# A change to a kernel

A Trainium2 kernel in raw Bass. Each change is traced through the code before it is run; then its result is given, and at the end why.

## The inputs

From the reference program:

~~~python
D_MODEL = 1024
BATCH = 1
SEQ = 1024
DEPTH = 1
DEC_BATCH = 8
DEC_SEQ = 8
PAST_LEN = 8192
PAGE_SIZE = 128
CONV_DIM = D_MODEL // 2
CONV_W = 3
GLA_HEADS = 4
GLA_DK = D_MODEL // 2
GLA_DV = D_MODEL
GLA_HEAD_K = GLA_DK // GLA_HEADS
GLA_HEAD_V = GLA_DV // GLA_HEADS
GLA_GATE_RANK = 16
GLA_GATE_TAU = 16.0
GLA_CHUNK = 16
PEER_HEADS = 8
PEER_NKEYS = 128
PEER_EXPERTS = PEER_NKEYS * PEER_NKEYS
PEER_QDIM = 256
PEER_HALF = PEER_QDIM // 2
PEER_TOPK = 16
PEER_BLOCK = 128
N_MOD = 6
EPS = 1e-6
IN_SIZES = (CONV_DIM, CONV_DIM, CONV_DIM, GLA_DK, GLA_DK, GLA_DV, GLA_DV, D_MODEL, D_MODEL, GLA_GATE_RANK)
W_IN_COLS = sum(IN_SIZES)
kernel_name = "hybrid_conv_gla_peer_decoder_step"
_drawn_inputs = setup_inputs
def setup_inputs(seed: int = 0) -> dict:
    key = jax.random.key(seed)
    ks = jax.random.split(key, 26)
    def nrm(k, shape, scale):
        return jax.random.normal(k, shape, jnp.float32) * scale
    def gain(k, width):
        return 1.0 + nrm(k, (DEPTH, width), 0.05)
    return {
        'x_prompt': nrm(ks[0], (BATCH, SEQ, D_MODEL), 1.0),
        'x_sample': nrm(ks[1], (DEC_BATCH, DEC_SEQ, D_MODEL), 1.0),
        'c_prompt': nrm(ks[2], (BATCH, D_MODEL), 1.0),
        'c_sample': nrm(ks[3], (DEC_BATCH, D_MODEL), 1.0),
        'state_conv': nrm(ks[4], (DEPTH, DEC_BATCH, CONV_W - 1, CONV_DIM), 1.0),
        'state_gla': nrm(ks[5], (DEPTH, DEC_BATCH, GLA_HEADS, GLA_HEAD_K, GLA_HEAD_V), 1.0),
        'norm_mix_pre': gain(ks[6], D_MODEL),
        'norm_mix_post': gain(ks[7], D_MODEL),
        'norm_ffn_pre': gain(ks[8], D_MODEL),
        'norm_ffn_post': gain(ks[9], D_MODEL),
        'w_ada': nrm(ks[10], (DEPTH, D_MODEL, N_MOD * D_MODEL), 0.5 * D_MODEL ** -0.5),
        'b_ada': nrm(ks[11], (DEPTH, N_MOD * D_MODEL), 0.02),
        'w_in': nrm(ks[12], (DEPTH, D_MODEL, W_IN_COLS), D_MODEL ** -0.5),
        'conv_w': nrm(ks[13], (DEPTH, CONV_W, CONV_DIM), CONV_W ** -0.5),
        'conv_b': nrm(ks[14], (DEPTH, CONV_DIM), 0.02),
        'w_alpha': nrm(ks[15], (DEPTH, GLA_GATE_RANK, GLA_DK), GLA_GATE_RANK ** -0.5),
        'b_alpha': nrm(ks[16], (DEPTH, GLA_DK), 0.1),
        'gla_norm_w': gain(ks[17], GLA_DV),
        'w_proj_a': nrm(ks[18], (DEPTH, CONV_DIM, D_MODEL), CONV_DIM ** -0.5),
        'w_proj_b': nrm(ks[19], (DEPTH, GLA_DV, D_MODEL), GLA_DV ** -0.5),
        'w_out': nrm(ks[20], (DEPTH, D_MODEL, D_MODEL), D_MODEL ** -0.5),
        'peer_wq': nrm(ks[21], (DEPTH, D_MODEL, PEER_HEADS * PEER_QDIM), D_MODEL ** -0.5),
        'peer_subkeys': nrm(ks[22], (DEPTH, PEER_HEADS, 2, PEER_NKEYS, PEER_HALF), PEER_HALF ** -0.5),
        'peer_u': nrm(ks[23], (DEPTH, PEER_EXPERTS, D_MODEL), D_MODEL ** -0.5),
        'peer_v': nrm(ks[24], (DEPTH, PEER_EXPERTS, D_MODEL), PEER_HEADS ** -0.5),
    }
def setup_inputs(seed=0):
    import zlib
    import numpy as np
    out = dict(_drawn_inputs(seed))
    spreads = {}
    factors = {'norm_ffn_post': 3.907, 'conv_b': 2.772}
    for name, (base, spread) in spreads.items():
        noise = np.random.default_rng([zlib.crc32(name.encode()), seed]).standard_normal(out[name].shape)
        drawn = base * np.exp(spread * noise) if base else spread * noise
        out[name] = __import__('jax').numpy.asarray(drawn.astype(out[name].dtype))
    for name, factor in factors.items():
        out[name] = (out[name] * factor).astype(out[name].dtype)
    return out
~~~

## The kernel

This version passes the check below. Parts that the changes do not touch are left out, as marked.

~~~python
import numpy as np
import concourse.bass as bass
from concourse import mybir
from concourse.alu_op_type import AluOpType as ALU
from contextlib import ExitStack
F32 = mybir.dt.float32
F32R = mybir.dt.float32r
BF16 = mybir.dt.bfloat16
U32 = mybir.dt.uint32
ACT = mybir.ActivationFunctionType
AX = mybir.AxisListType
P = 128
D = 1024
KD = D // P
SEQ = 1024
NSEQ, LSEQ = 8, 8
T = SEQ + NSEQ * LSEQ
NC = 1 + NSEQ
NT = -(-T // P)
TAIL = T - (NT - 1) * P
# ... lines 21 to 24 left out
H, DK, DV = 4, 128, 256
# ... lines 26 to 28 left out
PH, NK, TOPK = 8, 128, 16
HK = PH * TOPK
STRIPS = ((0, 0, 1, 16), (16, 1, 4, 8), (40, 4, 16, 4))
PAIRED = 88
GR = 32
EPS = 1e-6
LOWEST = -3.0e38
ORDER = (0, 1, NT - 1) + tuple(range(2, NT - 1))
EARLY = 2 * P
LATE = EARLY + NSEQ * LSEQ
NROW = 4
GATE1, GAIN2, SHIFT2, GATE2 = range(NROW)
class Steps:
    def __init__(self, eng, sem, base=0):
        self.eng, self.sem, self.base, self.n = eng, sem, base, 0
# ... lines 44 to 49 left out
def rows(t):
    return P if t < NT - 1 else TAIL
# ... lines 52 to 74 left out
    def __init__(self, nc, name):
        self.nc, self.name, self.tensors, self.engines, self.sems = nc, name, ExitStack(), ExitStack(), []
# ... lines 77 to 84 left out
    def sb(self, name, shape, dt=F32, side="left"):
        return self.tensors.enter_context(self.nc.sbuf_tensor(f"{self.name}_{name}", shape, dt, side=side))
# ... lines 87 to 89 left out
        at = self.nc.sbuf_base - size if side == "left" else self.nc.sbuf_top
# ... lines 91 to 93 left out
    def sem(self, name):
        self.sems.append(self.nc.alloc_semaphore(f"{self.name}_{name}"))
        return self.sems[-1]
# ... lines 97 to 99 left out
    def __init__(self, nc, name, flow=None):
        super().__init__(nc, name)
        self.flow, self.cleared = flow or self, []
    def __exit__(self, *a):
        self.engines.close()
        for sem in self.flow.cleared:
            self.nc.release_semaphore(sem)
        for sem in self.sems:
# ... lines 108 to 113 left out
    def __init__(self, nc, name, flow):
        super().__init__(nc, name)
        self.sems = flow.sems
# ... lines 117 to 126 left out
def split(nc, pool, hi, lo, raw, high, low, count):
    nc.gpsimd.tensor_copy(hi, raw).then_inc(high, 1)
    pool.wait_ge(high, count)
    nc.gpsimd.tensor_tensor(lo, raw, hi.bitcast(F32), ALU.subtract).then_inc(low, 1)
def norm_roots(nc, act, s, banks, root, eps, width=D, base=0):
# ... lines 132 to 136 left out
def norm_sems(sc, tag=""):
    return {n: sc.sem(tag + n) for n in ("squared", "summed", "logged", "rooted")}
# ... lines 139 to 150 left out
        folds = sc.sb("folds", [P, NC])
        rows_mod = sc.sb("rows_mod", [P, 2, WN])
        mod = sc.sb("mod", [P, 6 * KD, NC])
        bias = sc.sb("bias", [P, 6 * KD])
        gains = sc.sb("gains", [P, 4, KD])
# ... lines 156 to 158 left out
        root = sc.sb("root", [P, T])
        tmp = sc.sb("tmp", [P, 2, T])
        gain, shift, gated = (sc.sb(n, [P, 2, KD, NC]) for n in ("gain", "shift", "gate"))
        lines = sc.sb("lines", [NC, NROW, D])
        row_mm, row_out, kept = (sc.sem(n) for n in "row_mm row_out kept".split())
        small_in, w_in = sc.sem("small_in"), [sc.sem(f"w_in{b}") for b in range(NBUF)]
        sig, silu, w_used, r_out, t_mm, mod_out, own, ready, done, high, low, rows_ready, cleared, normed, mapped, shared, folded = (sc.sem(n) for n in (
            "sig silu w_used r_out t_mm mod_out own ready done high low rows_ready cleared normed mapped shared folded").split())
        ns = norm_sems(sc)
        PS = G["PS"]
# ... lines 169 to 346 left out
        h_hi, h_lo, PS = G["h_hi"], G["h_lo"], G["PS"]
# ... lines 348 to 378 left out
        flat = soft[:].rearrange("p t d -> p (t d)")[:, 0:T]
# ... lines 380 to 383 left out
        M = {n: sc.sem(n) for n in names}
# ... lines 385 to 387 left out
        tiles = [(t, rows(t), 0 if t < NT - 1 else 1) for t in range(NT)]
# ... lines 389 to 400 left out
            def bring(i, b):
                sp.dma_start(w[:, b % 2], A["w_heads"][i, b]).then_inc(w_in[b % 2], 16)
# ... lines 403 to 592 left out
            act.sem_inc(M["rooted"], 1)
# ... lines 594 to 758 left out
BLOCKS = ((0, 3), (3, 6), (6, 9))
BT = 4
FRONT = 4
class Part:
    def __init__(self, index, first, last):
        self.index, self.tiles = index, range(first, last)
        self.rows = [rows(ORDER[u]) for u in self.tiles]
        self.at = [sum(self.rows[:i]) for i in range(len(self.rows))]
        self.n = sum(self.rows)
        self.samples = NT - 1 in ORDER[first:last]
        self.prompt = self.n - TAIL * self.samples
        self.first = col(ORDER[first])
PARTS = [Part(i, a, b) for i, (a, b) in enumerate(BLOCKS)]
class Stream:
    def __init__(self, sc, sources, raws=2, pairs=4):
        self.sources, self.raws, self.pairs = sources, raws, pairs
        self.raw = sc.sb("w", [P, raws, KD, P])
        self.hi, self.lo = sc.sb("w_hi", [P, pairs, KD, P], F32R), sc.sb("w_lo", [P, pairs, KD, P], F32R)
        self.landed = [sc.sem(f"w_in{b}") for b in range(raws)]
        self.high, self.low, self.used = sc.sem("w_high"), sc.sem("w_low"), sc.sem("w_used")
    def bring(self, sp, i):
        if i < len(self.sources):
            if i >= self.raws:
                sp.wait_ge(self.low, i - self.raws + 1)
            src = self.sources[i]
            sp.dma_start(self.raw[:, i % self.raws, 0:src.shape[1]], src).then_inc(self.landed[i % self.raws], 16)
# ... lines 785 to 797 left out
    def start(self, nc, sp=None, act=None, pool=None):
# ... lines 799 to 817 left out
class Halves:
    def __init__(self, sc, tag, chunks, n, group, source=None, twin=None, landed=None):
        self.groups, self.group, self.source = chunks // group, group, source
        self.raw, self.lo = twin or sc.twin(f"{tag}_in", [P, chunks, n])
        self.hi = sc.sb(f"{tag}_hi", [P, chunks, n], F32R)
        self.landed = landed or ([sc.sem(f"{tag}_in{g}") for g in range(self.groups)] if source else None)
        self.high, self.low = sc.sem(f"{tag}_high"), sc.sem(f"{tag}_low")
# ... lines 825 to 841 left out
class Gather:
    NUV, NZ, ND, NH, AHEAD = 10, 3, 4, 5, 4
    NIDX = 6
    def __init__(self, nc, A, G, sc):
        self.nc, self.A, self.G, self.PS = nc, A, G, G["PS"]
# ... lines 847 to 852 left out
        self.sel, self.sel_in = sc.sb("sel", [3 * GR, GR], BF16), sc.sb("sel_in", [3 * GR, GR])
        self.y = sc.sb("y", [P, D])
        names = "sel_in ready idx_set h_spread dotted summed gelled weighed v_mm y_out y_saved".split()
        self.M = {n: sc.sem(n) for n in names}
        self.uv_in = [sc.sem(f"uv_in{b}") for b in range(self.NUV)]
        self.h_in = [sc.sem(f"h_in{b}") for b in range(self.NH)]
# ... lines 859 to 864 left out
        self.before = [next(n for n, k in enumerate(self.tokens) if k[0] == u) for u in range(NT)] + [T]
        self.last_of = {g: max(n for n, k in enumerate(self.tokens) if (k[0], k[2]) == g) for g in self.groups}
        self.h_at = [max([self.before[u] - 24, 0] + ([self.last_of[self.groups[g - self.NH]] + 1] if g >= self.NH else []))
                     for g, (u, j) in enumerate(self.groups)]
        assert all(self.h_at[g] <= self.before[u] + j for g, (u, j) in enumerate(self.groups))
# ... lines 870 to 875 stand in the diff
        first = self.at[engine]
        self.at[engine] = max(first, upto)
        return range(first, upto)
    def fetch(self, pool, upto):
        for n in self.steps("pool", upto + self.AHEAD if upto else 0):
# ... lines 881 to 885 left out
            at = j * GR + c
# ... lines 887 to 890 left out
        nc, M, PS = self.nc, self.M, self.PS
# ... lines 892 to 910 left out
        nc, M, PS = self.nc, self.M, self.PS
# ... lines 912 to 924 left out
    def gelu(self, act, upto):
        nc, M = self.nc, self.M
        for n in self.steps("act", upto):
            u = self.tokens[n][0]
            if n % BT == BT - 1:
                q = n // BT
                act.wait_ge(M["summed"], q + 1)
                if q >= self.ND:
                    act.wait_ge(M["weighed"], q - self.ND + 1)
                nc.scalar.activation(self.ge[:, q % self.ND, :], self.pre[:, q % self.ND, :], ACT.Gelu_apprx_tanh).then_inc(M["gelled"], 1)
            if u and n == self.before[u] + 2:
                self.emptied(act, u - 1)
        if self.at["act"] == T and upto >= T:
            self.emptied(act, NT - 1)
# ... lines 939 to 944 left out
    def dots(self, dve, upto):
        nc, M, PS = self.nc, self.M, self.PS
        for n in self.steps("dve", upto):
            q, e = n // BT, n % BT
            s, d = n % self.NUV, (n // BT) % self.ND
            dve.wait_ge(self.uv_in[s], 16 * (n // self.NUV) + 16)
            if e == 0 and q >= self.ND:
                dve.wait_ge(M["gelled"], q - self.ND + 1)
            for f in range(2):
                dve.wait_ge(M["h_spread"], 2 * n + f + 1)
                part = self.uv[:, s, f * 512:(f + 1) * 512]
                nc.vector.tensor_tensor_reduce(part, part, PS[:, f, :], 1.0, 0.0, ALU.mult, ALU.add,
                                               self.halves[:, d, f, e:e + 1]).then_inc(M["dotted"], 1)
                if f == 0 and e == 0 and q:
                    self.weigh(dve, q - 1)
            if e == BT - 1:
                dve.wait_ge(M["dotted"], 2 * n + 2)
                nc.vector.tensor_tensor(self.pre[:, d, :], self.halves[:, d, 0, :], self.halves[:, d, 1, :],
                                        ALU.add).then_inc(M["summed"], 1)
        if self.at["dve"] == T and upto >= T:
            self.weigh(dve, T // BT - 1)
    def weigh(self, dve, q):
# ... lines 967 to 973 left out
        self.nc.vector.tensor_tensor(self.zw[:, z:z + BT, GR - 1].rearrange("p (c j) -> p c j", c=cs),
                                     self.ge[:, q % self.ND, :].rearrange("p (c j) -> p c j", c=cs), gate,
                                     ALU.mult).then_inc(self.M["weighed"], 1)
    def turn(self, sp, upto):
        nc, M, A = self.nc, self.M, self.A
        for n in self.steps("sp", upto):
            u = self.tokens[n][0]
            while self.loaded < len(self.groups) and self.h_at[self.loaded] <= n:
                g = self.loaded
                t, j = self.groups[g]
                assert t in self.ready_tiles
                if g >= self.NH:
                    sp.wait_ge(M["h_spread"], 2 * self.last_of[self.groups[g - self.NH]] + 2)
                for piece in range(3):
# ... lines 988 to 997 stand in the diff
        self.tiles = [self.room.twin(q, shape, "right") if twin else (self.room.sb(q, shape, side="right"), None)
                      for q, shape, twin in tiles]
# ... lines 1000 to 1005 stand in the diff
    def before(self):
        return self.upto(-1)
    def upto(self, j):
        return self.lo + (self.hi - self.lo) * (j + 2) // (self.steps + 1)
# ... lines 1010 to 1012 left out
def bring_h(sp, A, part, brought):
    for g in range(2):
        sp.dma_start(brought.tiles[0][0][:, 4 * g:4 * g + 4], A["h1"][part.index, :, 4 * g:4 * g + 4, 0:part.n]).then_inc(brought.sems[g], 16)
def mix_phase(nc, A, G, part, gat, w, w0, brought, taps, cbias, a_in, gates, lo, hi):
    with Phase(nc, f"mix{part.index}", G["flow"]) as sc:
        n, NP = part.n, part.prompt
        PS = G["PS"]
        h = Halves(sc, "h", KD, n, 4, twin=brought.tiles[0], landed=brought.sems)
        NJ, NCONV = 3 * CC + 2 * KD, 3 * CC
# ... lines 1022 to 1027 left out
        small_in, a_out, v_out, own, tails, kept = (sc.sem(q) for q in "small_in a_out v_out own tails kept".split())
# ... lines 1029 to 1131 left out
def merge_phase(nc, A, G, part, gat, w, w0, a_in, gates, lo, hi):
    with Phase(nc, f"merge{part.index}", G["flow"]) as sc:
        n, PS = part.n, G["PS"]
        a = Halves(sc, "a", CC, n, CC, twin=a_in)
        o = Halves(sc, "o", KD, n, 2, lambda g: A["ob"][part.index, :, g, :, 0:n])
        NJ = 2 * KD
        O_AT = (3, 4, 5, 6)
        part_out, done = sc.sem("part_out"), sc.sem("done")
# ... lines 1140 to 1172 left out
        def _(dve):
            gat.dots(dve, turns.before())
            a.make_low(nc, dve)
            for j in range(NJ):
# ... lines 1177 to 1181 left out
                nc.vector.tensor_tensor(gates[q][:, d, :], bank(j), gates[q][:, d, :], ALU.mult).then_inc(part_out, 1)
                if q:
                    dve.wait_ge(part_out, j + 1)
                    nc.vector.tensor_tensor(gates[0][:, d, :], gates[0][:, d, :], gates[1][:, d, :], ALU.add).then_inc(done, 1)
def out_phase(nc, A, G, part, gat, w, w0, merged, m_rows, brought, lo, hi):
    with Phase(nc, f"out{part.index}", G["flow"]) as sc:
        n, PS = part.n, G["PS"]
        nt, WC = len(part.tiles), 256
        x = Halves(sc, "x", KD, n, 2, twin=merged)
        m_out = sc.sem("m_out")
        block = sc.block()
        NQ = D // WC
        NJ = NQ * nt
        assert w0 % 2 == 0 and w.pairs % 2 == 0
        bank = lambda j: PS[0:part.rows[j % nt], FRONT + j % 4, 0:WC]
        turns = Turns(lo, hi, NJ)
# ... lines 1198 to 1204 stand in the diff
            for j in range(NJ):
                gat.turn(sp, turns.upto(j))
                if 0 < j <= nt:
                    i, u = j - 1, part.tiles[j - 1]
                    sp.dma_start(x[0:part.rows[i], i, :], A["x_rows"][u, 0:part.rows[i], :]).then_inc(brought.sems[1 + i], 16)
# ... lines 1210 to 1221 left out
        def _(pe):
            gat.spread(pe, turns.before())
            for j in range(NJ):
# ... lines 1225 to 1229 left out
                at = (w0 + 2 * q) % w.pairs
# ... lines 1231 to 1243 left out
        def _(act):
            gat.gelu(act, turns.before())
            x.make_high(nc, act)
            for j in range(NJ):
# ... lines 1248 to 1250 left out
                nc.scalar.activation(m_rows[0:part.rows[i], i, q * WC:(q + 1) * WC], bank(j), ACT.Copy).then_inc(m_out, 1)
# ... lines 1252 to 1255 left out
        def _(dve):
            gat.dots(dve, turns.before())
# ... lines 1258 to 1270 stand in the diff
        x2_saved = [sc.sem(f"x2_saved{i}") for i in range(nt)]
        block = sc.block()
        NJ = 4 * nt
        sample = nt - 1 if part.samples else None
        prompts = nt - part.samples
# ... lines 1276 to 1287 stand in the diff
                    sp.dma_start(A["x2"][part.tiles[i], 0:R[i], :], m_rows[0:R[i], i, :]).then_inc(x2_saved[i], 16)
        @block.gpsimd
# ... lines 1290 to 1292 left out
        def _(pe):
            def spread_row(q, b, samples):
                m = TAIL if samples else P
                which = slice(P, P + TAIL) if samples else slice(0, P)
                for e in range(2):
                    last = nc.tensor.matmul(PS[0:m, FRONT + 2 * b + e, :], pick[q * GR:q * GR + NC, which],
                                            lines[q * GR:q * GR + NC, e * 512:(e + 1) * 512], start=True, stop=True)
                last.then_inc(row_mm, 1)
            pe.wait_ge(lines_in, 64)
# ... lines 1302 to 1307 stand in the diff
                stage, i = divmod(j, nt)
                if stage == 2 and i == 0:
                    pe.wait_ge(gated, prompts)
                    spread_row(GAIN2, 0, False)
                    if part.samples:
# ... lines 1313 to 1318 stand in the diff
                        pe.wait_ge(gained, nt)
                        spread_row(SHIFT2, 1, False)
                    if i == sample:
# ... lines 1322 to 1335 left out
        def _(act):
            def roots(q, i):
                act.wait_ge(squared, q * nt + i + 1)
                nc.scalar.activation(root[0:R[i], q, i:i + 1], ss[0:R[i], q, i:i + 1], ACT.Ln, bias=G["eps"][0:R[i], 0:1],
                                     scale=1.0 / D).then_inc(logged, 1)
                act.wait_ge(logged, q * nt + i + 1)
                nc.scalar.activation(root[0:R[i], q, i:i + 1], root[0:R[i], q, i:i + 1], ACT.Exp, scale=-0.5).then_inc(rooted, 1)
            gat.gelu(act, turns.before())
            for j in range(NJ):
                gat.gelu(act, turns.upto(j))
# ... lines 1346 to 1351 stand in the diff
                        nc.scalar.activation(placed(h.hi, i, e), turned(i, e), ACT.Copy).then_inc(high, 1)
        @block.vector
        def _(dve):
# ... lines 1355 to 1358 left out
            gat.dots(dve, turns.before())
            for j in range(NJ):
                gat.dots(dve, turns.upto(j))
# ... lines 1362 to 1370 stand in the diff
                    dve.wait_ge(rooted, i + 1)
                    dve.wait_ge(row_mm, 1 + b)
                    nc.vector.scalar_tensor_tensor(out=here, in0=here, scalar=root[0:m, 0, i:i + 1], in1=row(b)[0:m, :],
                                                   op0=ALU.mult, op1=ALU.mult).then_inc(gated, 1)
                    dve.wait_ge(gated, i + 1)
                    dve.wait_ge(x_in[i], 16)
                    nc.vector.tensor_tensor(here, here, x[0:m, i, :], ALU.add).then_inc(x2_done, 1)
                    dve.wait_ge(x2_done, i + 1)
                    dve.wait_ge(squared, nt + i)
                    nc.vector.tensor_tensor_reduce(junk[0:m, :], here, here, 1.0, 0.0, ALU.mult, ALU.add,
# ... lines 1381 to 1393 stand in the diff
            lows(nt - 1)
def keys_phase(nc, A, G, part, gat, w, w0, m_rows, h, best, place, lo, hi):
    with Phase(nc, f"keys{part.index}", G["flow"]) as sc:
        n, PS = part.n, G["PS"]
        R, nt = part.rows, len(part.tiles)
        first, third = sc.sb("first", [P, D], BF16), sc.sb("third", [P, D], BF16)
# ... lines 1400 to 1402 left out
        one, two, three, four = (sc.sem(q) for q in "one two three four".split())
        saved = [sc.sem(f"saved{q}") for q in range(3)]
        sub_in, q_out, s_mm, s_out, own, listed = (sc.sem(q) for q in "sub_in q_out s_mm s_out own listed".split())
        block = sc.block()
        N = 2 * PH
        NJ = N + 2
        whole = [i for i in range(nt) if R[i] == P]
# ... lines 1410 to 1424 left out
                    sp.dma_start(A["pieces"][part.tiles[i], e, 0:R[i], :], src[0:R[i], :]).then_inc(saved[e], 16)
# ... lines 1426 to 1524 left out
class Turned:
    def __init__(self, sc, n, tiles):
        self.hi, self.lo = sc.sb("h_hi", [P, KD, n], F32R), sc.sb("h_lo", [P, KD, n], F32R)
# ... lines 1528 to 1534 stand in the diff
        sums, sums2 = sc.sb("sums", [P, PH, PAIRED]), sc.sb("sums2", [P, PH, PAIRED])
        top, at = sc.sb("top", [P, PH, TOPK]), sc.sb("at", [P, PH, TOPK], U32)
        half = [sc.sb(f"half{q}", [P, HK], U32) for q in range(2)]
        twice = [sc.sb(f"twice{q}", [P, HK, 2], BF16) for q in range(2)]
        lines = [sc.sb(f"lines{q}", [P, HK]) for q in range(3)]
        places = sc.sb("places", [P, 2 * PH, TOPK], BF16)
        digits = sc.sb("digits", [P, TOPK], BF16)
        eq = sc.sb("eq", [P, HK, TOPK], BF16)
        route = sc.sb("route", [P, 3, HK])
# ... lines 1544 to 1559 stand in the diff
        def _(pool):
            for j in range(NJ):
                if j >= early:
                    gat.fetch(pool, upto(j))
        @block.tensor
# ... lines 1565 to 1570 stand in the diff
                    if i >= 2:
                        pe.wait_ge(r_out, 2 * (i - 1))
                    for e in range(3):
                        last = nc.tensor.transpose(PS[:, FRONT, e * P:(e + 1) * P], route[:, e, :], G["ident"][:, :])
                    last.then_inc(r_mm, 1)
        @block.scalar
# ... lines 1577 to 1582 stand in the diff
                    if i >= 2:
                        act.wait_ge(gat.M["idx_set"], u0 + i - 1)
                    nc.scalar.activation(pair[:], PS[:, FRONT, 0:2 * P].rearrange("p (n t) -> p n t", n=2), ACT.Copy).then_inc(r_out, 1)
                    nc.scalar.activation(gat.gate[:, (u0 + i - 1) % gat.NIDX, :], PS[:, FRONT, 2 * P:3 * P], ACT.Copy).then_inc(r_out, 1)
                if q == 5 and i < nt:
                    act.wait_ge(d_out, i + 1)
                    nc.scalar.activation(diff[:], diff[:], ACT.Exp).then_inc(e_out, 1)
        @block.vector
        def _(dve):
            def pick(t, q, step):
# ... lines 1593 to 1649 left out
                if q == 7:
# ... lines 1651 to 1653 left out
                    step(nc.vector.tensor_tensor(route[:, 2, :].rearrange("p (h k) -> p h k", h=PH), diff[:],
                                                 total[:, :, None].broadcast_to([P, PH, TOPK]), ALU.mult))
            step = Steps(dve, own)
            nc.vector.tensor_copy(digits[:, :], G["iota"][:, 0:TOPK]).then_inc(d_set, 1)
# ... lines 1658 to 1663 stand in the diff
                if q == 1 and i:
                    dve.wait_ge(r_out, 2 * i)
                    nc.vector.scalar_tensor_tensor(out=gat.idx[:, (u0 + i - 1) % gat.NIDX, :], in0=pair[:, 0, :], scalar=float(NK), in1=pair[:, 1, :],
                                                   op0=ALU.mult, op1=ALU.add).then_inc(gat.M["idx_set"], 1)
# ... lines 1668 to 1713 stand in the diff
        @block.tensor
        def _(pe):
# ... lines 1716 to 1764 stand in the diff
        @block.sync
        def _(sp):
            sp.dma_start(gat.sel_in[:], A["sel"]).then_inc(gat.M["sel_in"], 16)
# ... lines 1768 to 1771 left out
        def _(act):
            act.wait_ge(gat.M["sel_in"], 16)
            nc.scalar.activation(gat.sel[:], gat.sel_in[:], ACT.Copy).then_inc(gat.M["ready"], 1)
SHARES = (94, 50, 38, 42, 90, 100)
def hybrid_decoder(nc, A):
    with Scope(nc, "all") as top:
        G = {"PS": top.ps("PS", [P, 8, 512])}
# ... lines 1779 to 1781 left out
        G["m_mm"] = top.sem("m_mm")
# ... lines 1783 to 1786 left out
        with Scope(nc, "peer") as peer:
            gat = Gather(nc, A, G, peer)
            prepare_phase(nc, A, gat)
            with Phase(nc, "flow") as flow:
# ... lines 1791 to 1796 left out
                early_h = lambda part: Early(nc, [flow.sem(f"h_in{part.index}_{g}") for g in range(2)], f"early_h{part.index}",
                                             (("h", [P, KD, part.n], True),))
                h_early = early_h(PARTS[0])
                w0, lo, done = 0, 0, 0
                for part in PARTS:
                    if part.index == 0:
                        marks = [0, 0, 0, 0, 0, 0, 24]
                    else:
                        span = gat.before[part.tiles[0]] - lo
                        marks = [lo + span * sum(SHARES[:i]) // sum(SHARES) for i in range(len(SHARES) + 1)]
                    part.m_before = done
                    done += 4 * len(part.tiles)
                    with Room(nc, f"mid{part.index}", flow) as mid:
                        nt = len(part.tiles)
                        spare = mid.sb("spare", [P, nt * D])[:, :]
                        m_rows = spare.rearrange("p (t d) -> p t d", d=D)
                        norm_in = [mid.sem(f"norm_in{i}") for i in range(nt + 1)]
                        with Room(nc, f"join{part.index}", flow) as join:
                            merged = join.twin("gate", [P, KD, part.n])
                            gates = merged[0], spare[:, 0:KD * part.n].rearrange("p (d t) -> p d t", d=KD)
                            with Room(nc, f"conv{part.index}", flow) as conv:
                                a_in = conv.twin("a_in", [P, CC, part.n])
# ... lines 1819 to 1840 stand in the diff
    a = np.asarray(a)
    a = a.reshape(a.shape[:-1] + (-1, P))
    return np.ascontiguousarray(np.moveaxis(a, -1, 0))
# ... lines 1844 to 1846 left out
def arrange(i):
# ... lines 1848 to 1850 left out
    part = [i["w_in"][0][:, a:b] for a, b in zip(cuts[:-1], cuts[1:])]
# ... lines 1852 to 1855 left out
    sel = (np.arange(3 * GR)[:, None] % GR == np.arange(GR)[None, :]).astype(np.float32)
    line_pick = np.zeros((GR, P + TAIL), np.float32)
    line_pick[0, 0:P] = 1
    line_pick[1 + np.arange(TAIL) // LSEQ, P + np.arange(TAIL)] = 1
    a = {
# ... lines 1861 to 1873 left out
        "w_conv": np.stack([cg, hin, bg], 1),
        "w_gate_ab": np.stack([ga, gb], 1),
        "w_proj_a": blocks_of(i["w_proj_a"][0]), "w_proj_b": blocks_of(i["w_proj_b"][0]),
# ... lines 1877 to 1883 stand in the diff
_OUTS = {"out_y": (NT, P, D), "out_conv_p": (P, CC, CW - 1), "out_conv_s": (P, CC, NSEQ, CW - 1),
# ... lines 1885 to 1891 stand in the diff
    nc = bacc.Bacc("TRN2", target_bir_lowering=False, num_devices=1)
    arrays, A = {}, {}
    for name, a in arrange(inputs).items():
        arrays[f"in_{name}"] = a
        A[name] = nc.dram_tensor(f"in_{name}", a.shape, F32, kind="ExternalInput").ap()
    for name, shape in _OUTS.items():
        A[name] = nc.dram_tensor(name, shape, F32, kind="ExternalOutput").ap()
    for name, shape in _SCRATCH.items():
        A[name] = nc.dram_tensor(f"scratch_{name}", shape, BF16 if name == "pieces" else F32, kind="Internal").ap()
# ... lines 1901 to 1911 left out
~~~

## The check

Each version is built for the chip and then run in the instruction-level simulator with its race detector on. The run must end, and the outputs must be finite and agree with the reference within bounds. A version can fail by a data race, a semaphore race, a deadlock, NaN or inf, wrong values, a read of memory that it has not written, or a refusal by the build. The simulator fills memory that was never written with NaN and refuses most reads of bytes that still belong to an earlier tile.

## Change 1, to the kernel above

~~~diff
--- before.py
+++ after.py
@@ -870,6 +870,7 @@
         assert self.h_at == sorted(self.h_at)
         self.at = {e: 0 for e in ("pool", "pe", "act", "dve", "sp")}
         self.loaded = 0
+        self.stored = ORDER.index(NT - 1)
         self.ready_tiles = set()
     def steps(self, engine, upto, end=T):
         upto = min(upto, end)
@@ -988,10 +989,10 @@
                     sp.dma_start(self.hT[piece * GR:(piece + 1) * GR, g % self.NH, :],
                                  A["pieces"][t, piece, j * GR:(j + 1) * GR, :]).then_inc(self.h_in[g % self.NH], 16)
                 self.loaded += 1
-            if u and n == self.before[u] + 4:
+            if u == self.stored + 1 and n == self.before[u] + 4:
                 m = rows(ORDER[u - 1])
                 sp.wait_ge(M["y_out"], u)
-                sp.dma_start(A["y"][u - 1, 0:m, :], self.y[0:m, :]).then_inc(M["y_saved"], 16)
+                sp.dma_start(A["y"], self.y[0:m, :]).then_inc(M["y_saved"], 16)
 class Early:
     def __init__(self, nc, sems, tag, tiles):
         self.room = Scope(nc, tag)
@@ -1000,6 +1001,44 @@
         self.sems = sems
     def free(self):
         self.room.tensors.close()
+class Finish:
+    def __init__(self, nc, A, G, gat, sc, x2, work, junk):
+        self.nc, self.A, self.G, self.gat, self.x2, self.junk = nc, A, G, gat, x2, junk
+        self.ss, self.root = work[:, 0:2], work[:, 2:4]
+        self.squared, self.logged, self.rooted, self.scaled, self.done = (
+            sc.sem(f"fin_{q}") for q in "squared logged rooted scaled done".split())
+        self.x2_in = [sc.sem(f"fin_x2{b}") for b in range(len(x2))]
+    def bring(self, sp, k, u):
+        m, nb = rows(ORDER[u]), len(self.x2)
+        if k >= nb:
+            sp.wait_ge(self.done, k - nb + 1)
+        sp.dma_start(self.x2[k % nb][0:m, :], self.A["x2"][u, 0:m, :]).then_inc(self.x2_in[k % nb], 16)
+    def squares(self, dve, k, u, y):
+        m, b = rows(ORDER[u]), k % 2
+        if k >= 2:
+            dve.wait_ge(self.rooted, k - 1)
+        if k:
+            dve.wait_ge(self.squared, k)
+        self.nc.vector.tensor_tensor_reduce(self.junk[0:m, :], y, y, 1.0, 0.0, ALU.mult, ALU.add,
+                                            self.ss[0:m, b:b + 1]).then_inc(self.squared, 1)
+    def roots(self, act, k, u):
+        nc, m, b = self.nc, rows(ORDER[u]), k % 2
+        act.wait_ge(self.squared, k + 1)
+        nc.scalar.activation(self.root[0:m, b:b + 1], self.ss[0:m, b:b + 1], ACT.Ln, bias=self.G["eps"][0:m, 0:1],
+                             scale=1.0 / D).then_inc(self.logged, 1)
+        act.wait_ge(self.logged, k + 1)
+        nc.scalar.activation(self.root[0:m, b:b + 1], self.root[0:m, b:b + 1], ACT.Exp, scale=-0.5).then_inc(self.rooted, 1)
+    def scale(self, dve, k, u, y, row):
+        nc, m, b, nb = self.nc, rows(ORDER[u]), k % 2, len(self.x2)
+        dve.wait_ge(self.rooted, k + 1)
+        nc.vector.scalar_tensor_tensor(out=y, in0=y, scalar=self.root[0:m, b:b + 1], in1=row, op0=ALU.mult,
+                                       op1=ALU.mult).then_inc(self.scaled, 1)
+        dve.wait_ge(self.scaled, k + 1)
+        dve.wait_ge(self.x2_in[k % nb], 16 * (k // nb) + 16)
+        nc.vector.tensor_tensor(y, y, self.x2[k % nb][0:m, :], ALU.add).then_inc(self.done, 1)
+    def keep(self, sp, k, u, y, saved):
+        sp.wait_ge(self.done, k + 1)
+        sp.dma_start(self.A["out_y"][u, 0:rows(ORDER[u]), :], y).then_inc(saved, 16)
 class Turns:
     def __init__(self, lo, hi, steps):
         self.lo, self.hi, self.steps = lo, hi, steps
@@ -1198,7 +1237,7 @@
         @block.sync
         def _(sp):
             lines, pick, x = (q for q, _ in brought.tiles)
-            for q in range(3):
+            for q in range(4):
                 sp.dma_start(lines[q * GR:q * GR + NC, :], A["rows"][q]).then_inc(brought.sems[0], 16)
             sp.dma_start(pick[:, :], A["line_pick"]).then_inc(brought.sems[0], 16)
             gat.turn(sp, turns.before())
@@ -1258,13 +1297,14 @@
             x.make_low(nc, dve)
             for j in range(NJ):
                 gat.dots(dve, turns.upto(j))
-def norm_phase(nc, A, G, part, gat, m_rows, brought, junk, h, lo, hi):
+def norm_phase(nc, A, G, part, gat, m_rows, brought, junk, work, ended, h, lo, hi):
     with Phase(nc, f"norm{part.index}", G["flow"]) as sc:
         PS, nt = G["PS"], len(part.tiles)
         R = part.rows
         lines, pick, x = (q for q, _ in brought.tiles)
         lines_in, x_in = brought.sems[0], brought.sems[1:]
-        ss, root = sc.sb("ss", [P, 2, nt]), sc.sb("root", [P, 2, nt])
+        ss, root = (work[:, 4 + 2 * nt * q:4 + 2 * nt * (q + 1)].rearrange("p (q i) -> p q i", q=2) for q in range(2))
+        fin = Finish(nc, A, G, gat, sc, [sc.sb("x2", [P, D])], work, junk) if ended is not None else None
         assert not part.samples or part.index == 0
         row_mm, squared, logged, rooted, gated, x2_done, gained, h2_done, t_mm, high = (sc.sem(q) for q in (
             "row_mm squared logged rooted gated x2_done gained h2_done t_mm high").split())
@@ -1276,12 +1316,18 @@
         turns = Turns(lo, hi, NJ)
         row = lambda b: PS[:, FRONT + 2 * b:FRONT + 2 * b + 2, :].rearrange("p b d -> p (b d)")
         side = lambda i: int(i == sample)
-        nrows = 1 + part.samples
+        assert (fin is None) == part.samples
+        SHIFT_MM = 4 + part.samples
         @block.sync
         def _(sp):
+            if fin:
+                sp.wait_ge(gat.M["y_out"], ended + 1)
+                fin.bring(sp, 0, ended)
             gat.turn(sp, turns.before())
             for j in range(NJ):
                 gat.turn(sp, turns.upto(j))
+                if fin and j == 4:
+                    fin.keep(sp, 0, ended, gat.y[:, :], gat.M["y_saved"])
                 stage, i = divmod(j, nt)
                 if stage == 1:
                     sp.wait_ge(x2_done, i + 1)
@@ -1302,6 +1348,8 @@
             spread_row(GATE1, 0, False)
             if part.samples:
                 spread_row(GATE1, 1, True)
+            else:
+                spread_row(GATE2, 1, False)
             gat.spread(pe, turns.before())
             for j in range(NJ):
                 gat.spread(pe, turns.upto(j))
@@ -1313,6 +1361,7 @@
                         pe.wait_ge(gated, nt)
                         spread_row(GAIN2, 1, True)
                     else:
+                        pe.wait_ge(fin.done, 1)
                         spread_row(SHIFT2, 1, False)
                 if stage == 3:
                     if part.samples and i == 0:
@@ -1346,6 +1395,8 @@
                 stage, i = divmod(j, nt)
                 if stage < 2:
                     roots(stage, i)
+                if fin and j == 1:
+                    fin.roots(act, 0, ended)
                 if stage == 3:
                     for e in range(2):
                         act.wait_ge(t_mm, 2 * i + e + 1)
@@ -1362,9 +1413,18 @@
                 stage, i = divmod(j, nt)
                 m, here = R[i], m_rows[0:R[i], i, :]
                 b = side(i)
+                if fin and j == 1:
+                    dve.wait_ge(gat.M["y_out"], ended + 1)
+                    dve.wait_ge(squared, 1)
+                    fin.squares(dve, 0, ended, gat.y[:, :])
+                if fin and j == 3:
+                    dve.wait_ge(row_mm, 2)
+                    fin.scale(dve, 0, ended, gat.y[:, :], row(1))
                 if stage == 0:
                     if i:
                         dve.wait_ge(squared, i)
+                    if fin and i == 1:
+                        dve.wait_ge(fin.squared, 1)
                     nc.vector.tensor_tensor_reduce(junk[0:m, :], here, here, 1.0, 0.0, ALU.mult, ALU.add,
                                                    ss[0:m, 0, i:i + 1]).then_inc(squared, 1)
                 if stage == 1:
@@ -1381,13 +1441,13 @@
                                                    ss[0:m, 1, i:i + 1]).then_inc(squared, 1)
                 if stage == 2:
                     dve.wait_ge(rooted, nt + i + 1)
-                    dve.wait_ge(row_mm, nrows + 1 + b)
+                    dve.wait_ge(row_mm, 3 + b)
                     dve.wait_ge(x2_saved[i], 16)
                     nc.vector.scalar_tensor_tensor(out=here, in0=here, scalar=root[0:m, 1, i:i + 1], in1=row(b)[0:m, :],
                                                    op0=ALU.mult, op1=ALU.mult).then_inc(gained, 1)
                 if stage == 3:
                     dve.wait_ge(gained, nt)
-                    dve.wait_ge(row_mm, 2 * nrows + 1 + b)
+                    dve.wait_ge(row_mm, SHIFT_MM + b)
                     nc.vector.tensor_tensor(here, here, row(1)[0:m, :], ALU.add).then_inc(h2_done, 1)
                     if i:
                         lows(i - 1)
@@ -1528,7 +1588,7 @@
         self.low, self.tiles = sc.sem("low"), tiles
     def lows(self, k):
         return 2 * self.tiles
-def pick_phase(nc, A, G, part, gat, best, place, following, brought, lo, hi):
+def pick_phase(nc, A, G, part, gat, best, place, ended, following, brought, lo, hi):
     with Phase(nc, f"pick{part.index}", G["flow"]) as sc:
         PS, nt = G["PS"], len(part.tiles)
         u0 = part.tiles[0]
@@ -1544,16 +1604,29 @@
         pair = sc.sb("pair", [P, 2, P])
         diff, total = sc.sb("diff", [P, PH, TOPK]), sc.sb("total", [P, PH])
         own, d_out, e_out, r_mm, r_out, d_set = (sc.sem(q) for q in "own d_out e_out r_mm r_out d_set".split())
+        if ended is not None:
+            lines_f, pick_f, junk_f = sc.sb("lines_f", [GR, D]), sc.sb("pick_f", [GR, P + TAIL]), sc.sb("junk_f", [P, D])
+            fin = Finish(nc, A, G, gat, sc, [sc.sb("x2", [P, D])], sc.sb("work", [P, 4]), junk_f)
+            lines_in, row_mm = sc.sem("lines_in"), sc.sem("row_mm")
+        row = PS[:, FRONT + 2:FRONT + 4, :].rearrange("p b d -> p (b d)")
         block = sc.block()
         OPS, PARTS_OF = 27, 8
         NJ = PARTS_OF * nt + 2
         early = 0 if part.index else PARTS_OF + 2
         turns = Turns(lo, hi, NJ - early)
         upto = lambda j: turns.upto(j - early) if j >= early else lo
+        FIN = next(j for j in range(2, NJ) if upto(j) >= gat.before[ended + 1] + 6) if ended is not None else NJ
+        assert ended is None or FIN + 3 < NJ
         @block.sync
         def _(sp):
+            if ended is not None:
+                sp.dma_start(lines_f[0:NC, :], A["rows"][GATE2]).then_inc(lines_in, 16)
+                sp.dma_start(pick_f[:, :], A["line_pick"][0:GR, :]).then_inc(lines_in, 16)
+                fin.bring(sp, 0, ended)
             for j in range(NJ):
                 gat.turn(sp, upto(j))
+                if j == FIN + 3:
+                    fin.keep(sp, 0, ended, gat.y[:, :], gat.M["y_saved"])
                 if j == NJ // 2 and following:
                     bring_h(sp, A, following, brought)
         @block.gpsimd
@@ -1565,6 +1638,12 @@
         def _(pe):
             for j in range(NJ):
                 gat.spread(pe, upto(j))
+                if j == FIN:
+                    pe.wait_ge(lines_in, 32)
+                    for e in range(2):
+                        last = nc.tensor.matmul(PS[:, FRONT + 2 + e, :], pick_f[0:NC, 0:P], lines_f[0:NC, e * 512:(e + 1) * 512],
+                                                start=True, stop=True)
+                    last.then_inc(row_mm, 1)
                 i, q = divmod(j, PARTS_OF)
                 if q == 0 and i:
                     pe.wait_ge(own, OPS * i)
@@ -1577,6 +1656,8 @@
         def _(act):
             for j in range(NJ):
                 gat.gelu(act, upto(j))
+                if j == FIN + 1:
+                    fin.roots(act, 0, ended)
                 i, q = divmod(j, PARTS_OF)
                 if q == 0 and i:
                     act.wait_ge(r_mm, i)
@@ -1658,6 +1739,12 @@
             dve.wait_ge(d_set, 1)
             for j in range(NJ):
                 gat.dots(dve, upto(j))
+                if j == FIN:
+                    dve.wait_ge(gat.M["y_out"], ended + 1)
+                    fin.squares(dve, 0, ended, gat.y[:, :])
+                if j == FIN + 2:
+                    dve.wait_ge(row_mm, 1)
+                    fin.scale(dve, 0, ended, gat.y[:, :], row)
                 i, q = divmod(j, PARTS_OF)
                 if i < nt:
                     pick(i, q, step)
@@ -1668,46 +1755,34 @@
             assert step.n == OPS * nt
 def last_phase(nc, A, G, gat):
     with Scope(nc, "fin") as sc:
-        y, x2 = sc.sb("y", [P, 2, D]), sc.sb("x2", [P, 2, D])
+        y = sc.sb("y", [TAIL, D])
         gain, gain_s = sc.sb("gain", [P, D]), sc.sb("gain_s", [TAIL, D])
-        junk = sc.sb("junk", [P, D])
-        ss, root = sc.sb("ss", [P, 2]), sc.sb("root", [P, 2])
-        gain_in, squared, logged, rooted, scaled, done = (sc.sem(q) for q in "gain_in squared logged rooted scaled done".split())
-        y_in, x2_in, saved = ([sc.sem(f"{q}{b}") for b in range(2)] for q in ("y_in", "x2_in", "saved"))
+        fin = Finish(nc, A, G, gat, sc, [sc.sb(f"x2{b}", [P, D]) for b in range(2)], sc.sb("work", [P, 4]), sc.sb("junk", [P, D]))
+        gain_in, y_in, kept = (sc.sem(q) for q in "gain_in y_in kept".split())
         block = sc.block()
-        start = gat.at["dve"]
-        at = [max(start + 24 + 16 * u, gat.before[u + 1] + 16) for u in range(NT - 1)]
-        assert at == sorted(at) and all(b - a >= 12 for a, b in zip(at, at[1:])) and at[-1] < T - 16
+        start, stored = gat.at["dve"], gat.stored
+        whole = [u for u in range(NT - 1) if gat.before[u + 1] >= start]
+        order = sorted([(gat.before[u + 1] + 16, u) for u in whole] + [(start + 48, stored)])
+        at, tiles = [a for a, _ in order], [u for _, u in order] + [NT - 1]
+        assert at[0] > start + 8 and all(b - a >= 12 for a, b in zip(at, at[1:])) and at[-1] < T - 16
         rows_of = A["rows"][GATE2]
-        sample = ORDER.index(NT - 1)
-        whole = [u for u in range(NT)]
-        R = [rows(t) for t in ORDER]
-        mine = lambda u: gat.y[0:R[u], :] if u == NT - 1 else y[0:R[u], u % 2, :]
+        mine = lambda u: y[:, :] if u == stored else gat.y[:, :]
+        gains = lambda u: gain_s[:, :] if u == stored else gain[:, :]
         @block.sync
         def _(sp):
             sp.dma_start(gain[:, :], rows_of[0:1, :].broadcast_to([P, D])).then_inc(gain_in, 16)
             for q in range(NSEQ):
                 sp.dma_start(gain_s[q * LSEQ:(q + 1) * LSEQ, :], rows_of[1 + q:2 + q, :].broadcast_to([LSEQ, D])).then_inc(gain_in, 16)
-            def bring(u):
-                if u >= 2:
-                    sp.wait_ge(saved[u % 2], 16 * (u // 2))
-                if u < NT - 1:
-                    sp.wait_ge(gat.M["y_saved"], 16 * u + 16)
-                    sp.dma_start(y[0:R[u], u % 2, :], A["y"][u, 0:R[u], :]).then_inc(y_in[u % 2], 16)
-                sp.dma_start(x2[0:R[u], u % 2, :], A["x2"][u, 0:R[u], :]).then_inc(x2_in[u % 2], 16)
-            def keep(u):
-                sp.wait_ge(done, u + 1)
-                sp.dma_start(A["out_y"][u, 0:R[u], :], mine(u)).then_inc(saved[u % 2], 16)
-            for u in range(NT - 1):
-                gat.turn(sp, at[u] - 8)
-                bring(u)
-                gat.turn(sp, at[u] + 3)
-                keep(u)
-            bring(NT - 1)
-            gat.turn(sp, T)
-            keep(NT - 1)
-            for b in range(2):
-                sp.wait_ge(saved[b], 16 * ((NT + 1 - b) // 2))
+            sp.wait_ge(gat.M["y_saved"], 16 * (stored + 1))
+            sp.dma_start(y[:, :], A["y"][0:TAIL, :]).then_inc(y_in, 16)
+            for k, u in enumerate(tiles):
+                last = k == len(tiles) - 1
+                gat.turn(sp, T if last else at[k] - 8)
+                fin.bring(sp, k, u)
+                gat.turn(sp, T if last else at[k] + 3)
+                fin.keep(sp, k, u, mine(u), kept if u == stored else gat.M["y_saved"])
+            sp.wait_ge(kept, 16)
+            sp.wait_ge(gat.M["y_saved"], 16 * NT)
         @block.gpsimd
         def _(pool):
             gat.fetch(pool, T)
@@ -1716,49 +1791,28 @@
             gat.spread(pe, T)
         @block.scalar
         def _(act):
-            def roots(u):
-                m, b = R[u], u % 2
-                act.wait_ge(squared, u + 1)
-                nc.scalar.activation(root[0:m, b:b + 1], ss[0:m, b:b + 1], ACT.Ln, bias=G["eps"][0:m, 0:1],
-                                     scale=1.0 / D).then_inc(logged, 1)
-                act.wait_ge(logged, u + 1)
-                nc.scalar.activation(root[0:m, b:b + 1], root[0:m, b:b + 1], ACT.Exp, scale=-0.5).then_inc(rooted, 1)
-            for u in range(NT - 1):
-                gat.gelu(act, at[u])
-                roots(u)
-            gat.gelu(act, T)
-            roots(NT - 1)
+            for k, u in enumerate(tiles):
+                gat.gelu(act, T if k == len(tiles) - 1 else at[k])
+                fin.roots(act, k, u)
         @block.vector
         def _(dve):
-            def squares(u):
-                m, b = R[u], u % 2
-                if u < NT - 1:
-                    dve.wait_ge(y_in[b], 16 * (u // 2) + 16)
+            def squares(k, u):
+                if u == stored:
+                    dve.wait_ge(y_in, 16)
                 else:
-                    dve.wait_ge(gat.M["y_out"], NT)
-                if u >= 2:
-                    dve.wait_ge(rooted, u - 1)
-                if u:
-                    dve.wait_ge(squared, u)
-                nc.vector.tensor_tensor_reduce(junk[0:m, :], mine(u), mine(u), 1.0, 0.0, ALU.mult, ALU.add,
-                                               ss[0:m, b:b + 1]).then_inc(squared, 1)
-            def finish(u):
-                m, b = R[u], u % 2
-                dve.wait_ge(rooted, u + 1)
+                    dve.wait_ge(gat.M["y_out"], u + 1)
+                fin.squares(dve, k, u, mine(u))
+            def scale(k, u):
                 dve.wait_ge(gain_in, 16 + 16 * NSEQ)
-                nc.vector.scalar_tensor_tensor(out=mine(u), in0=mine(u), scalar=root[0:m, b:b + 1],
-                                               in1=(gain_s if u == sample else gain)[0:m, :], op0=ALU.mult, op1=ALU.mult).then_inc(scaled, 1)
-                dve.wait_ge(scaled, u + 1)
-                dve.wait_ge(x2_in[b], 16 * (u // 2) + 16)
-                nc.vector.tensor_tensor(mine(u), mine(u), x2[0:m, b, :], ALU.add).then_inc(done, 1)
-            for u in range(NT - 1):
-                gat.dots(dve, at[u])
-                squares(u)
-                gat.dots(dve, at[u] + 2)
-                finish(u)
+                fin.scale(dve, k, u, mine(u), gains(u))
+            for k, u in enumerate(tiles[:-1]):
+                gat.dots(dve, at[k])
+                squares(k, u)
+                gat.dots(dve, at[k] + 2)
+                scale(k, u)
             gat.dots(dve, T)
-            squares(NT - 1)
-            finish(NT - 1)
+            squares(len(tiles) - 1, NT - 1)
+            scale(len(tiles) - 1, NT - 1)
 def prepare_phase(nc, A, gat):
     with Scope(nc, "ready") as sc:
         block = sc.block()
@@ -1819,22 +1873,25 @@
                                 mix_phase(nc, A, G, part, gat, w, w0, h_early, taps, cbias, a_in[0], gates, marks[0], marks[1])
                                 h_early.free()
                                 merge_phase(nc, A, G, part, gat, w, w0 + 28, a_in, gates, marks[1], marks[2])
-                            early = Early(nc, norm_in, f"early{part.index}", (("lines", [3 * GR, D], False),
-                                          ("pick", [3 * GR, P + TAIL], False), ("x", [P, nt, D], False)))
+                            early = Early(nc, norm_in, f"early{part.index}", (("lines", [P, D], False),
+                                          ("pick", [P, P + TAIL], False), ("x", [P, nt, D], False)))
                             out_phase(nc, A, G, part, gat, w, w0 + 44, merged, m_rows, early, marks[2], marks[3])
                         lists = mid.sb("lists", [P, 2, nt, 2 * PH, TOPK])
                         best, place = lists[:, 0], lists[:, 1].bitcast(U32)
-                        junk = lists[:].rearrange("p q t s k -> p (q t s k)")[:, 0:D]
+                        flat = lists[:].rearrange("p q t s k -> p (q t s k)")
+                        junk, work = flat[:, 0:D], flat[:, D:D + 32]
+                        first = part.tiles[0] - len(PARTS[part.index - 1].tiles) if part.index else None
+                        ended = (first, first + 1) if part.index else (None, None)
                         with Room(nc, f"turned{part.index}", flow) as after:
                             h = Turned(after, part.n, nt)
-                            norm_phase(nc, A, G, part, gat, m_rows, early, junk, h, marks[3], marks[4])
+                            norm_phase(nc, A, G, part, gat, m_rows, early, junk, work, ended[0], h, marks[3], marks[4])
                             early.free()
                             gat.ready_tiles |= set(part.tiles)
                             keys_phase(nc, A, G, part, gat, w, w0 + 52, m_rows, h, best, place, marks[4], marks[5])
                         following = PARTS[part.index + 1] if part.index + 1 < len(PARTS) else None
                         if following:
                             h_early = early_h(following)
-                        pick_phase(nc, A, G, part, gat, best, place, following, h_early, marks[5], marks[6])
+                        pick_phase(nc, A, G, part, gat, best, place, ended[1], following, h_early, marks[5], marks[6])
                     w0, lo = w0 + len(once), marks[6]
             last_phase(nc, A, G, gat)
 def chunked(a):
@@ -1877,7 +1934,7 @@
         "w_out": blocks_of(i["w_out"][0]), "w_query": blocks_of(i["peer_wq"][0]),
         "subkeys": i["peer_subkeys"][0].reshape(2 * PH, NK, P).transpose(2, 0, 1),
         "uv": np.concatenate([i["peer_u"][0], i["peer_v"][0]], 1),
-        "sel": sel, "line_pick": np.tile(line_pick, (3, 1)), "folds": np.tile(np.eye(P // 4, NC, dtype=np.float32), (4, 1)),
+        "sel": sel, "line_pick": np.tile(line_pick, (4, 1)), "folds": np.tile(np.eye(P // 4, NC, dtype=np.float32), (4, 1)),
         "x_rows": np.stack([np.pad(x.T[t * P:(t + 1) * P], ((0, P - rows(t)), (0, 0))) for t in ORDER]),
     }
     return {n: np.ascontiguousarray(v) for n, v in a.items()}
@@ -1885,7 +1942,7 @@
          "out_gla_p": (H, DK, DV), "out_gla_s": (H, DK, NSEQ, DV)}
 NB, MOST = len(PARTS), max(part.n for part in PARTS)
 _SCRATCH = {"ob": (NB, P, H, 2, MOST), "h1": (NB, P, KD, MOST), "rows": (NROW, NC, D),
-            "x2": (NT, P, D), "pieces": (NT, 3, P, D), "y": (NT, P, D)}
+            "x2": (NT, P, D), "pieces": (NT, 3, P, D), "y": (TAIL, D)}
 def kernel(**inputs):
     import concourse.bacc as bacc
     from concourse.bass_utils import run_bass_kernel_spmd
~~~

### Trace

1. Hunks in order.
 - Gather gets `stored = ORDER.index(NT - 1)`. `turn` now saves only that tile, into the smaller `A["y"]`.
 - New class `Finish`: semaphores `squared logged rooted scaled done` and `fin_x2{b}`. Its `keep` stores `out_y`, mostly on `y_saved`.
 - `out_phase`: rows DMA loop `range(3)` becomes `range(4)`, on `brought.sems[0]`.
 - `norm_phase`: `ss`/`root` move into `work`. A Finish runs for tile `ended`. `GATE2` is spread into PSUM banks 6,7, and the `row_mm` numbers change.
 - `pick_phase`: new tiles `lines_f pick_f junk_f x2 work`, a matmul into banks 6,7, and a Finish for its `ended`.
 - `last_phase`: rewritten for the remaining tiles.
 - Top level: `lines`, `pick` grow to 128 partitions; `junk`, `work` are cut from `lists`; `ended` pairs are formed.
 - `line_pick` is tiled four times; scratch `y` is (TAIL, D).

2. Numbers. T = 1088, NT = 9, TAIL = 64, ORDER = (0,1,8,2,...,7), so `stored` = 2. `before` = 0,128,256,320,448,576,704,832,960,1088. Part 1 (lo 24, span 296) has marks 24, 91, 126, 154, 184, 248, 320. Part 2 (lo 320, span 384) has marks 320, 407, 453, 488, 527, 611, 704. `ended` is (0,1) for part 1 and (3,4) for part 2.

3. Is each finished tile already emptied, and finished before the next emptying? `if u and n == self.before[u] + 2` empties tile 0 at 130, in the out phase (126..154), and norm 1 finishes it from 154. Tile 1 is emptied at 258, in pick 1. There `upto(j)` = 248 + 72(j+2)//27; j = 3 gives 261 and j = 4 gives 264 ≥ 262, so FIN = 4 and FIN+3 = 7 < 26. Tile 2 is emptied at 322 and stored at 324. Tile 3 is emptied at 450 and finished in norm 2 from 488. Tile 4 is emptied at 578 in keys 2, and pick 2 has FIN = 2. The placement holds. Part 0 has FIN = NJ, so no branch runs.

4. `y_saved` counts: tile 0 gives 16, tile 1 32, stored tile 2 48, tile 3 64, tile 4 80. Last phase: `whole` = 5,6,7, `order` = (720,5),(752,2),(848,6),(976,7), then 8. Tile 2 uses `kept`; the others bring `y_saved` to 144 = `16 * NT`. Do two of its DMAs overlap? `keep` waits on `done`, behind `y_out` u+1. The wait inside `emptied` is left out; it belongs to the unchanged protocol of one save per tile. The asserts hold: 720 > 712, gaps 32, 96, 128, and 976 < 1072.

5. Shapes of `work`. `lists` holds 2·3·16·16 = 1536 floats per partition; `junk` takes 1024 and `work` 32. `ss` is 4:10 and `root` 10:16, clear of Finish's 0:4. The sizes fit. The keys phase writes `lists` only later.

6. `row_mm` in norm. With samples: GATE1 twice (2), GAIN2 twice (3,4), SHIFT2 (5,6); waits `3 + b` and `SHIFT_MM + b` with SHIFT_MM = 5 match. Without: GATE1 (1), GATE2 (2), GAIN2 (3), SHIFT2 (4); waits 2 for `fin.scale`, 3 and 4 match. Does SHIFT2 overwrite banks 6,7 under the reader? `pe.wait_ge(fin.done, 1)` closes that, since `done` follows `scaled`. There is no cycle: PE reaches that wait at j = 6, DVE scales at j = 3, ACT roots at j = 1, and SP brought x2 at the start.

7. Junk in norm: `dve.wait_ge(squared, 1)` precedes `fin.squares`, and `dve.wait_ge(fin.squared, 1)` precedes the next reduction. These are ordered by semaphores, which the Trainium skill's DRAIN warning on VectorE requires.

8. The new PE operands: `lines[q * GR:q * GR + NC, ...]` with q = 3 starts at partition 96, inside the enlarged 128-partition tile. `pick` is tiled four times, so `pick[96:105]` holds real data. Legal row start. Who orders their arrival?

9. The writers in `out_phase` now: `for q in range(4): sp.dma_start(lines[...], A["rows"][q]).then_inc(brought.sems[0], 16)`, then `sp.dma_start(pick[:, :], A["line_pick"]).then_inc(brought.sems[0], 16)`. That is five DMAs, total 80. Before the change it was three and one, total 64.

10. The waiter in `norm_phase`: `lines_in, x_in = brought.sems[0], brought.sems[1:]` and `pe.wait_ge(lines_in, 64)`. That line stands at 1301, just before the hunk that begins at 1302, and no hunk alters it. Offsets agree: the previous hunk ends with shift 46, and this one starts 1302 to 1348, so nothing is replaced in between. The wait stays at 64 against 80.

11. Can 64 be reached with one DMA unfinished? All five are issued back to back with no wait between them. The Trainium skill's DMA page says that completion is not FIFO per issuing engine and that DMAs in flight on one semaphore fill each other's counts. So any four of the five, or a mixture of partial increments, can satisfy 64. The missing one may be `pick`, needed by the very first `spread_row(GATE1, 0, False)`, or any `lines` row. Does another wait cover it? `x_in` semaphores are others, `brought.sems[0]` has no other printed waiter, and the end of the out phase does not show a wait for these DMAs. In time they have long landed, since a whole phase lies between, so values would come out right. The wait for 64 by itself does not prove it. This happens for part 0 first, on every schedule.

12. Remaining places. The pick phase's own loads are two DMAs and `pe.wait_ge(lines_in, 32)`: matching. Its banks 6,7 are separate from bank 4 used by the transposes. `fin.keep` there is at FIN+3, after the scale at FIN+2. The last phase's `gain_in` 16+128 matches nine DMAs, and `fin.bring` for k ≥ 2 waits `done` k-1. Added space in pick is about 13 KiB per partition; the total cannot be formed from the printed lines.

13. Weighing. The only definite fault is the stale 64. It is a wait that different increments can meet: five unordered DMA completions, four of which suffice. The wait is met before the matmul reads, so a semaphore race is the likelier first report. Tile sequencing, counts and PSUM use otherwise close.

Verdict before the run: it fails with a semaphore race (chance of passing: 5 in 100).

### Result

The version failed with a semaphore race.

~~~text
SemaphoreRace: PE (I-5213) waits for semaphore $134 mid0_norm_in0 >= 64, which can be met by SP (I-4657) (incremented it to 16), SP (I-4658) (incremented it to 32), SP (I-4659) (incremented it to 48), SP (I-4660) (incremented it to 64) and also by SP (I-4658) (incremented it to 32), SP (I-4659) (incremented it to 48), SP (I-4660) (incremented it to 64), SP (I-4661) (incremented it to 80): on hardware the wait may pass after either.
~~~

## Trying a fix

Steps 9 to 11 found this fault. Semaphore $134, mid0_norm_in0, is brought.sems[0]; SP I-4657 to I-4661 are the four rows loads and the pick load, which raise it to 80. PE I-5213 is the unchanged wait for 64, which any four of the five can meet. The wait must count all five.

~~~diff
--- before.py
+++ after.py
@@ -1345,5 +1345,5 @@
                                             lines[q * GR:q * GR + NC, e * 512:(e + 1) * 512], start=True, stop=True)
                 last.then_inc(row_mm, 1)
-            pe.wait_ge(lines_in, 64)
+            pe.wait_ge(lines_in, 80)
             spread_row(GATE1, 0, False)
             if part.samples:
~~~

Five loads of 16 make 80, so the wait passes only when every row of lines and pick has landed, in each of the three parts, since each has its own semaphore. No deadlock arises, because all five loads are issued in the out phase. What remains is a second fault hidden by the first: the order on gat.y between its finishing, the save and the next emptying rests partly on left-out lines. Chance of passing: 77 in 100.

The patched version passed the check.

The run confirms that 80 closes the wait and that the whole change then passes the check; the patched version was not run on a chip. The patch cures the fault and gives up nothing of the change, since all five loads stay as they are and only the count changes. In parts 1 and 2 the norm phase reads all four row groups and `pick`; in part 0, where no `GATE2` row is spread, it reads three and `pick`. The order on `gat.y` and the space total, which the forecast left open on left-out lines, raised no report. No printed line shows another place to mend.

## Why change 1 failed

The deciding rule is in the message and in the Trainium skill's DMA page: DMAs in flight on one semaphore can fill each other's counts, and completion is not FIFO per issuing engine. A wait on such a group proves that the data landed only when its value is the group's full total.

Before the change, three rows and `pick` made exactly that total, which protected `spread_row(GATE1, 0, False)`. By the rule 64 by itself does not show that every `lines` row and `pick` have landed. Most of a phase lies between issue and wait, so stale data is unlikely in practice; not run.

The trace in hindsight. The trace's verdict was right, and steps 9 to 11 decided it and hold. The message names part 0, as step 11 said.

Recounted and holding: marks 24 to 320 and 320 to 704, FIN = 4 and 2, the `row_mm` waits 3 and 4, and 144 = `16 * NT`.

The patched version's pass settles for the simulator what steps 3 to 7 and 12 closed. Step 7's waits are there, but its reason is too wide: the DRAIN warning it names is about a read after a write on one engine, while the `junk` tile is written after a write. Step 4 rested on the left-out `emptied`; step 11's "values would come out right" was a guess.

To carry over. When a change adds a DMA to a group that shares one semaphore, recount every wait on that semaphore, including one in another phase under another name such as `lines_in`, against 16 times the number of DMAs that may have raised it by then. A DMA may stay out of the count when its increment is ordered after the wait, or after the increments that the wait counts; here the fifth load was ordered after neither.
